# A change to a kernel

A Trainium2 kernel in Tile for eight cores. Each change is traced through the code before it is run; then its result is given, and at the end why.

## The inputs

From the reference program:

~~~python
D_MODEL = 1024
BATCH = 1
SEQ = 256
DEPTH = 1
N_META = 16
D_SSM = D_MODEL // 2
SSM_GROUP = 16
N_SSM_GROUPS = D_SSM // SSM_GROUP
SSM_STATE = 64
D_CONV = D_MODEL // 2
CONV_WIDTH = 31
N_EXPERTS = 32
TOP_K = 4
D_EXPERT = D_MODEL
SWIGLU_LIMIT = 7.0
SWIGLU_ALPHA = 1.702
RMS_EPS = 1e-6
LN_EPS = 1e-5
DT_MIN = 1e-3
DT_MAX = 1e-1
D_IN_PROJ = D_SSM + 2 * D_CONV + 2 * D_MODEL
kernel_name = "hybrid_s5_conformer_moe_block"
~~~

The reference program's inputs, by name, type and shape, before any split over the cores:

~~~text
x: bfloat16 [1, 256, 1024]
meta_tokens: bfloat16 [16, 1024]
norm_mix_g: bfloat16 [1, 1024]
w_in: bfloat16 [1, 1024, 3584]
ssm_a_re: bfloat16 [1, 32, 64]
ssm_a_im: bfloat16 [1, 32, 64]
ssm_log_dt: bfloat16 [1, 32]
ssm_b_re: bfloat16 [1, 32, 64, 16]
ssm_b_im: bfloat16 [1, 32, 64, 16]
ssm_c_re: bfloat16 [1, 32, 16, 64]
ssm_c_im: bfloat16 [1, 32, 16, 64]
ssm_d: bfloat16 [1, 512]
w_s5_lin: bfloat16 [1, 512, 1024]
w_s5_gate: bfloat16 [1, 512, 1024]
conv_dw_w: bfloat16 [1, 31, 1, 512]
conv_dw_b: bfloat16 [1, 512]
conv_ln_g: bfloat16 [1, 512]
conv_ln_b: bfloat16 [1, 512]
w_conv_out: bfloat16 [1, 512, 1024]
w_out: bfloat16 [1, 1024, 1024]
norm_ffn_g: bfloat16 [1, 1024]
router_w: bfloat16 [1, 1024, 32]
router_b: bfloat16 [1, 32]
w_gate_up: bfloat16 [1, 32, 1024, 2048]
b_gate_up: bfloat16 [1, 32, 2048]
w_down: bfloat16 [1, 32, 1024, 1024]
b_down: bfloat16 [1, 32, 1024]
norm_final_g: bfloat16 [1024]
~~~

## The kernel

This version passes the check below. Parts that the changes do not touch are left out, as marked.

~~~python
import math
from concourse import mybir
import concourse.bass as bass
BF = mybir.dt.bfloat16
F32 = mybir.dt.float32
U32 = mybir.dt.uint32
ACT = mybir.ActivationFunctionType
ALU = mybir.AluOpType
CORES = ("core_a", "core_b", "hbm")
GROUPS = [list(range(8))]
SYNC = mybir.DependencyInfo(mybir.DependencyClass.Sync, mybir.DependencyReason.DATA)
D = 1024
NM = 16
T = 272
RMS_EPS = 1e-6
LN_EPS = 1e-5
DEPTH = 4
SBUF_BYTES = 206 * 1024
class Arena:
    def __init__(self, pool):
        self.pool, self.live = pool, []
    def __call__(self, shape, dt, name, a=0, b=99, at=None):
# ... lines 23 to 34 left out
        t = self.pool.tile(shape, dt, name=name, offset=off)
# ... lines 36 to 51 left out
def kernel(tc, ins, outs):
    with tc.sbuf_pool(name="arena", bufs=1) as pool:
        _kernel(tc, ins, outs, Arena(pool))
def _kernel(tc, ins, outs, al):
    nc = tc.nc
    V, A, G, P, S = nc.vector, nc.scalar, nc.gpsimd, nc.tensor, nc.sync
    mm = P.matmul
    TT = G.tensor_tensor
    TS = G.tensor_scalar
    pid = nc.partition_id()
    X = mybir.AxisListType.X
# ... lines 63 to 65 left out
    def ps(shape, name, tag, dt=F32):
        return mps.tile(shape, dt, name=name, tag=tag, bufs=1 if tag == "v" else 2)
# ... lines 68 to 102 left out
    A.activation(out=warm[:, 0:1], in_=warm[:, 1:2], func=ACT.Exp)
    A.dma_start(out=aim_b[:], in_=ins["ssm_a_im"][0].rearrange("(s b) p -> (b p) s", s=2))
    A.dma_start(out=are_b[:], in_=ins["ssm_a_re"][0].rearrange("(s b) p -> (b p) s", s=2))
    A.dma_start(out=xm[:], in_=ins["meta_tokens"][:, :])
# ... lines 107 to 110 left out
        S.dma_start(out=ldt_b[64 * b:64 * b + 64, :], in_=src.to_broadcast([64, 2]))
# ... lines 112 to 114 left out
    first = [
        (xt[:, 0], ins["x"][0, 0:128, :]),
        (xt[:, 1], ins["x"][0, 128:256, :]),
        (wvu[:, :, 64:128], win[:, :, bass.ds(pid * 64, 64)]),
        (wvu[:, :, 0:64], win[:, :, bass.ds(pid * 64 + 512, 64)]),
        (wg[:], win[:, :, bass.ds(pid * 64 + 1024, 64)]),
# ... lines 121 to 124 left out
        S.dma_start(out=o, in_=i)
    gup, dnp, pieces, slot = {}, {}, [], {}
    def wload(t, src):
        d = S.dma_start(out=t, in_=src)
        if len(pieces) >= DEPTH:
            tc.add_manual_dep(d.ins, pieces[-DEPTH].ins.name, SYNC, reason="stream depth")
        pieces.append(d)
    def load_expert(e, a):
        i = 0
        def piece(name):
            nonlocal i
            t = al([128, 2, 512], BF, name, a + i // 8 * 2 if a else 0, 99, at=slot.get((e - 3, i)))
            slot[e, i] = al.last
            i += 1
            return t
# ... lines 140 to 155 left out
    def load_all(e, a):
        for _ in load_expert(e, a):
            pass
# ... lines 159 to 196 left out
    ET = mybir.EngineType
    with tc.manual_schedule(engines={ET.PE, ET.Activation, ET.DVE, ET.Pool}):
        env = _mixer(tc, locals())
    mixps.close()
    qs = tc.psum_pool(name="qs", bufs=1, reuse_waits="tile")
    with qs as qs:
        _experts(tc, ins, outs, al, qs, {**locals(), **env})
def _mixer(tc, e):
    nc, al, ps, ins = (e[n] for n in "nc al ps ins".split())
    V, A, G, P, mm, TT, TS, X = (e[n] for n in "V A G P mm TT TS X".split())
    mps = e["mps"]
    warm = e["warm"]
    (xt, xm, xm8, aim_b, are_b, ldt_b, gmix, bre, bim, wvu, wg, wga, wgb, craw, dsk, dwb, dwr, lng, lnb, grow, wlin,
     wgat, wcnv, wout, xo, rw_b, gfp, rb_b, cA, yA) = (e[n] for n in (
         "xt xm xm8 aim_b are_b ldt_b gmix bre bim wvu wg wga wgb craw dsk dwb dwr lng lnb grow wlin "
         "wgat wcnv wout xo rw_b gfp rb_b cA yA").split())
    def sm(name, b=3, n=2):
        return al([128, n], F32, name, 0, b)
# ... lines 215 to 220 left out
    wu = mps.tile([128, 302], F32, name="wu")
    def busy(n):
        for _ in range(n):
            mm(wu[:, 0:256], ones[:], onesb[:], start=True, stop=True)
    onesb = al([128, 256], BF, "onesb", 0, 7)
    V.memset(onesb[:], 0.0)
    busy(18)
    ident = al([128, 128], BF, "ident")
    identf = al([128, 128], F32, "identf")
    for t in (ident, identf):
        G.memset(t[:], 1.0)
        G.affine_select(out=t[:], in_=t[:], pattern=[[-1, 128]], compare_op=ALU.is_equal, fill=0.0,
# ... lines 233 to 235 left out
    iota_t = al([128, T], F32, "iota_t", 0, 1)
    G.iota(iota_t[:], pattern=[[1, T]], base=0, channel_multiplier=0, allow_small_or_imprecise_dtypes=True)
    nhalf = al([128, 3], F32, "nhalf")
    V.memset(nhalf[:], -0.5)
# ... lines 240 to 253 left out
    V.tensor_reduce(out=s16[:], in_=identf[:].rearrange("p (t a) -> p t a", a=8), op=ALU.add, axis=X)
    bcol = al([128, 2], BF, "bcol", 0, 6)
    sel = al([128, 32], BF, "sel")
    V.memset(sel[:], 0.0)
    with nc.allow_low_precision(reason="sums of one 1 and zeros"):
        V.tensor_reduce(out=bcol[:], in_=identf[:].rearrange("p (e a) -> p a e", a=32)[:, 0:2], op=ALU.add, axis=X)
        V.tensor_reduce(out=sel[:, 0:16], in_=identf[:].rearrange("p (r a) -> p a r", a=16), op=ALU.add, axis=X)
    id2 = al([128, 64], BF, "id2", 0, 2)
    V.tensor_add(id2[:], ident[:, 0:64], ident[:, 64:128])
    V.tensor_scalar(out=id2[:], in0=id2[:], scalar1=0.5, scalar2=None, op0=ALU.mult)
    nident = al([128, 128], BF, "nident", 0, 3)
    V.tensor_scalar(out=nident[:], in0=identf[:], scalar1=-1.0, scalar2=None, op0=ALU.mult)
    dt_, lamh, th, tnh, thr, tmp2, phi, decay, em1, om = (
        sm(n) for n in ("dt_", "lamh", "th", "tnh", "thr", "tmp2", "phi", "decay", "em1", "om"))
    MAGIC = 12582912.0
    C1 = 6.28125
    C2 = 2 * math.pi - C1
    TURN = 6.28318
    A.activation(out=dt_[:], in_=ldt_b[:], func=ACT.Exp)
    A.activation(out=warm[:, 0:1], in_=warm[:, 1:2], func=ACT.Silu)
    V.tensor_tensor(out=th[:], in0=aim_b[:], in1=dt_[:], op=ALU.mult)
    V.tensor_scalar(out=tmp2[:], in0=th[:], scalar1=1.0 / (2 * math.pi), scalar2=MAGIC, op0=ALU.mult, op1=ALU.add)
    V.tensor_scalar(out=tmp2[:], in0=tmp2[:], scalar1=-MAGIC, scalar2=None, op0=ALU.add)
    V.scalar_tensor_tensor(out=thr[:], in0=tmp2[:], scalar=-C1, in1=th[:], op0=ALU.mult, op1=ALU.add)
    V.scalar_tensor_tensor(out=thr[:], in0=tmp2[:], scalar=-C2, in1=thr[:], op0=ALU.mult, op1=ALU.add)
    V.tensor_scalar(out=thr[:], in0=thr[:], scalar1=3.1415925, scalar2=-3.1415925, op0=ALU.min, op1=ALU.max)
    V.tensor_scalar(out=phi[:], in0=thr[:], scalar1=1.0 / (2 * math.pi), scalar2=None, op0=ALU.mult)
    V.tensor_tensor(out=lamh[:], in0=are_b[:], in1=dt_[:], op=ALU.mult)
    sth, shf = sm("sth"), sm("shf")
    A.activation(out=sth[:], in_=thr[:], func=ACT.Sin)
    A.activation(out=shf[:], in_=thr[:], func=ACT.Sin, scale=0.5)
    A.activation(out=tnh[:], in_=lamh[:], func=ACT.Tanh, scale=0.5)
# ... lines 286 to 288 left out
        V.tensor_scalar(out=ang[:, s], in0=iota_t[:], scalar1=phi[:, s:s + 1], scalar2=None, op0=ALU.mult)
    jk = al([128, D], BF, "jk", 0, 1)
    jk2 = al([128, D], BF, "jk2", 0, 1)
    A.activation(out=jk[:], in_=xt[:, 0], func=ACT.Square, scale=1.0 / 32, accum_out=ss[:, 0:1])
    V.scalar_tensor_tensor(out=jk2[:], in0=xt[:, 1], scalar=1.0 / D, in1=xt[:, 1], op0=ALU.mult, op1=ALU.mult,
                           accum_out=ss[:, 1:2])
    sm8 = sm("sm8", 1, 1)
    V.scalar_tensor_tensor(out=jk2[:, 0:128], in0=xm8[:], scalar=1.0 / D, in1=xm8[:], op0=ALU.mult, op1=ALU.mult,
                           accum_out=sm8[:])
# ... lines 298 to 308 left out
    def transpose(k):
        pts[k] = pt = ps([128, T], "pt", "tp", BF)
        for j in range(2):
            P.transpose(pt[:, 16 + 128 * j:144 + 128 * j], xt[:, j, k::8], ident[:])
        P.transpose(pt[:, 0:16], xm[:, k::8], ident[0:16, 0:16])
    def evac(k):
        if k % 2:
            A.activation(out=hT[:, k], in_=pts[k][:], func=ACT.Copy, scale=gmf[:, k:k + 1])
        else:
            V.tensor_scalar(out=hT[:, k], in0=pts[k][:], scalar1=gmf[:, k:k + 1], scalar2=None, op0=ALU.mult)
    def project(k):
        mm(zvu[:], wvu[:, k], hT[:, k], start=(k == 0), stop=(k == 7))
        mm(zg[:], wg[:, k], hT[:, k], start=(k == 0), stop=(k == 7))
    transpose(0)
    transpose(1)
    pss = ps([16, 1], "pss", "v")
    mm(pss[:], s16[:], sm8[:], start=True, stop=True)
    V.tensor_copy(ss[0:16, 2:3], pss[:])
    V.tensor_scalar(out=rs[:], in0=ss[:], scalar1=RMS_EPS, scalar2=None, op0=ALU.add)
# ... lines 328 to 347 left out
        V.tensor_scalar(out=dgx[:, 16 + 128 * j:144 + 128 * j], in0=identf[:], scalar1=rs[:, j:j + 1], scalar2=None,
                        op0=ALU.mult)
    V.tensor_scalar(out=dgx[0:16, 0:16], in0=identf[0:16, 0:16], scalar1=rs[0:16, 2:3], scalar2=None, op0=ALU.mult)
# ... lines 351 to 353 left out
    prs = ps([128, T], "prs", "v")
    mm(prs[:, 16:272], onesf[:], dgx[:, 16:272], start=True, stop=True)
    mm(prs[:, 0:16], onesf[0:16], dgx[0:16, 0:16], start=True, stop=True)
    project(6)
    project(7)
    pd = ps([128, 16], "pd", "bu", BF)
    P.transpose(pd[:], dwr[:], ident[0:16, 0:16])
    pb = ps([128, 2, 2, 128], "pb", "bu", BF)
    for c in range(2):
        for s in range(2):
            P.transpose(pb[64:128, c, s, :], bx[:, c, s].rearrange("p g h -> p (g h)"), ident[:])
    dwp = al([128, 16], BF, "dwp", 0, 2)
    btl = al([128, 2, 2, 128], BF, "btl", 0, 3)
# ... lines 367 to 371 left out
        V.tensor_scalar(out=frc[:, s], in0=ang[:, s], scalar1=MAGIC, scalar2=None, op0=ALU.add)
        V.scalar_tensor_tensor(out=frc[:, s], in0=frc[:, s], scalar=-MAGIC, in1=ang[:, s], op0=ALU.add,
                               op1=ALU.subtract)
    rsb = al([128, T], F32, "rsb", 1, 4)
    A.copy(out=rsb[:], in_=prs[:])
    A.copy(out=btl[64:128], in_=pb[64:128])
    sinT = al([128, 2, T], BF, "sinT", 0, 3)
    cosT = al([128, 2, T], BF, "cosT", 0, 3)
    A.activation(out=sinT[:], in_=frc[:], func=ACT.Sin, scale=-TURN)
    A.activation(out=ang[:], in_=frc[:], func=ACT.Abs)
    vu = al([128, T], BF, "vu", 2, 3)
    zgs = al([64, T], F32, "zgs", 2, 3)
    sg = al([64, T], F32, "sg", 2, 3)
    bs = al([128, 2, 2, T], BF, "bs", 2, 3)
    nr, ni, q1, q2, q3, q4, den, ar, ai, cr, ci = (
# ... lines 387 to 390 left out
    V.tensor_scalar(out=om[:], in0=tnh[:], scalar1=-0.5, scalar2=0.5, op0=ALU.mult, op1=ALU.add)
    V.reciprocal(out=om[:], in_=om[:])
    V.reciprocal(out=den[:], in_=den[:])
    V.tensor_mul(em1[:], tnh[:], om[:])
    V.tensor_scalar(out=decay[:], in0=em1[:], scalar1=1.0, scalar2=None, op0=ALU.add)
    V.scalar_tensor_tensor(out=nr[:], in0=shf[:], scalar=-2.0, in1=shf[:], op0=ALU.mult, op1=ALU.mult)
    V.tensor_mul(zgs[:], zg[:], rsb[0:64])
    V.tensor_mul(vu[64:128], zvu[64:128], rsb[64:128])
    A.activation(out=sg[:], in_=zgs[:], func=ACT.Tanh, scale=0.5)
    pc = ps([128, 2, 64], "pc", "bu", BF)
    for c in range(2):
        for b in range(2):
            P.transpose(pc[64 * b:64 * b + 64, c, :], craw[:, c, :], ident[0:64, 0:64])
    cT = al([128, 2, 64], F32, "cT", 1, 3)
    A.copy(out=cT[:], in_=pc[:])
    zz = ps([128, 2, 256], "zz", "v")
    for k in range(8):
        mm(zz[:, 0], wga[:, k], hT[:, k, NM:T], start=(k == 0), stop=(k == 7))
    pbu = {}
    for c in range(2):
        for s in range(2):
            pbu[c, s] = p = ps([128, T], "pbu", "tp" if c else "bu")
            mm(p[:], btl[64:128, c, s, :], vu[64:128, :], start=True, stop=True)
    V.scalar_tensor_tensor(out=sg[:], in0=sg[:], scalar=1.0, in1=rsb[0:64], op0=ALU.add, op1=ALU.mult)
    V.tensor_tensor(out=c2[0:64, 30:302], in0=zvu[0:64, :], in1=sg[:], op=ALU.mult)
    V.tensor_copy(c2[64:128, 29:301], c2[0:64, 30:302])
    A.activation(out=cosT[:], in_=ang[:], func=ACT.Sin, scale=-TURN, bias=hpi[:])
    for c in range(2):
        for s in range(2):
            A.copy(out=bs[:, c, s], in_=pbu[c, s][:])
    tb = al([128, 4, 2, T], BF, "tb", 3, 3)
    wr = al([128, 2, T], BF, "wr", 3, 3)
# ... lines 423 to 429 left out
    V.tensor_scalar(out=dgd[64:128, :], in0=identf[64:128, 64:128], scalar1=dskf[64:128, :], scalar2=None,
                    op0=ALU.mult)
# ... lines 432 to 449 left out
    def cmul(o, c, i):
        TT(out=ctt[:, o].rearrange("p s (g h) -> p s g h", g=4),
           in0=cT[:, c].rearrange("p (g h) -> p g h", g=4).unsqueeze(1).to_broadcast([128, 2, 4, 16]),
           in1=cm[:, i].unsqueeze(3).to_broadcast([128, 2, 4, 16]), op=ALU.mult)
# ... lines 454 to 457 left out
    def rotate(i, s):
        pvs[i, s] = p = ps([128, T], "pvs", "bu")
        mm(p[:], ident[:], tb[:, 2 * i, s], start=True, stop=False)
        mm(p[:], (nident if i else ident)[:], tb[:, 2 * i + 1, s], start=False, stop=True)
    def scan(i, s):
        V.tensor_tensor_scan(out=(wi if i else wr)[:, s], data0=decay[:, s:s + 1].to_broadcast([128, T]),
                             data1=pvs[i, s][:], initial=0.0, op0=ALU.mult, op1=ALU.add)
    busy(6)
# ... lines 466 to 469 left out
    A.activation(out=exc[:], in_=cps[:], func=ACT.Identity, bias=dwbf[0:64])
    pat = dict(repeat="R (a k) f -> S (R a) k f", sizes={"k": 4})
    i1 = ex1.remote_dma_broadcast_einops(cA[:], exc[:], remote_sem=ex1.sems[0], **pat)
    A.activation(out=warm[:, 0:1], in_=warm[:, 1:2], func=ACT.Gelu)
# ... lines 474 to 485 left out
    yps = ps([128, 256], "yps", "v")
    mm(yps[64:128, :], dgd[64:128, :], vu[64:128, NM:T], start=True, stop=False)
    def back(i, s, last=False):
        c, w, tr = ((0, wr, cosT), (1, wi, sinT), (2, wr, sinT), (2, wi, cosT))[i]
        V.tensor_mul(pr[:, i, s], w[:, s, NM:T], tr[:, s, NM:T])
        return lambda: mm(yps[64:128, :], ctl[:, c, s, :], pr[:, i, s, :], start=False, stop=last)
    TT(out=ctl[:, 1], in0=ctt[:, 1], in1=ctt[:, 0], op=ALU.subtract)
    cmul(2, 0, 1)
# ... lines 494 to 504 left out
    for f in todo:
        f()
    todo = [back(1, 1), back(3, 1, True)]
    for f in todo:
        f()
    exy = al([128, 256], BF, "exy", 3, 4)
    A.activation(out=exy[64:128], in_=yps[64:128], func=ACT.Gelu)
    A.activation(out=warm[:, 0:1], in_=warm[:, 1:2], func=ACT.Silu)
    for o in (sga, sgb):
        A.activation(out=o[:], in_=o[:], func=ACT.Tanh, scale=0.5)
# ... lines 515 to 527 left out
        V.tensor_tensor(out=cen[:, k], in0=cA[:, k], in1=pm[:], op=ALU.subtract)
        A.activation(out=sq[:, k], in_=cen[:, k], func=ACT.Square)
    pwT = ps([128, 8, 128], "pwT", "bu", BF)
    for k in range(8):
        P.transpose(pwT[:, k, :], wout[:, k::8], ident[:])
    gffn = al([64, D], BF, "gffn", 4, 7)
    gfin = al([64, D], BF, "gfin", 4, 11)
    pgb = {}
    for h in range(2):
        pgb[h] = ps([64, 512], "pgb", "z")
        mm(pgb[h][:], ones[0:1, 0:64], grow[:, 0, 512 * h:512 * h + 512], start=True, stop=True)
    busy(4)
    pv = ps([128, 2], "pv", "tp")
# ... lines 541 to 543 left out
    V.tensor_scalar(out=sga[:], in0=sga[:], scalar1=0.25, scalar2=0.25, op0=ALU.mult, op1=ALU.add)
    V.tensor_scalar(out=sgb[:], in0=sgb[:], scalar1=0.5, scalar2=0.5, op0=ALU.mult, op1=ALU.add)
    lr = sm("lr", 4, 2)
    V.tensor_scalar(out=lr[:], in0=pv[:], scalar1=LN_EPS, scalar2=None, op0=ALU.add)
    TT(out=lr[:], in0=lr[:], in1=nhalf[:, 0:2], op=ALU.pow)
    woT = al([128, 8, 128], BF, "woT", 3, 4)
    A.copy(out=woT[:], in_=pwT[:])
    for h in range(2):
        A.copy(out=gffn[:, 512 * h:512 * h + 512], in_=pgb[h][:])
    pxo = ps([128, 8, 64], "pxo", "bu", BF)
    for k in range(8):
        P.transpose(pxo[:, k, :], xo[:, k::8], ident[0:64, 0:64])
    xoT = al([128, 8, 64], BF, "xoT", 3, 5)
    V.tensor_copy(xoT[:], pxo[:])
# ... lines 558 to 560 left out
        V.tensor_scalar(out=dgl[:, 128 * j:128 * j + 128], in0=identf[:], scalar1=lr[:, j:j + 1], scalar2=None,
                        op0=ALU.mult)
    plr = ps([128, 256], "plr", "tp")
    mm(plr[:], onesf[:], dgl[:], start=True, stop=True)
    cb = al([128, 4, 256], BF, "cb", 4, 5)
    for k in range(4):
        V.tensor_tensor(out=cen[:, k], in0=cen[:, k], in1=plr[:], op=ALU.mult)
    def silu(k):
        A.activation(out=cb[:, k], in_=cen[:, k], func=ACT.Silu, scale=lngf[:, k:k + 1], bias=lnbf[:, k:k + 1])
# ... lines 570 to 585 left out
    A.activation(out=sa2[:], in_=pa2[:], func=ACT.Tanh, scale=0.5)
# ... lines 587 to 589 left out
    for k in range(2):
        mm(pyb[:], wcnv[:, k], cb[:, k], start=(k == 0), stop=False)
    pw2 = ps([128, 32], "pw2", "v")
    for k in range(8):
        for i in range(2):
            mm(pw2[:], woT[:, k], rwh[:, i, k], start=(k + i == 0), stop=(k == 7 and i == 1))
    for k in range(2, 4):
        mm(pyb[:], wcnv[:, k], cb[:, k], start=False, stop=(k == 3))
    ma = al([128, 256], F32, "ma", 5, 5)
    mb = al([128, 256], F32, "mb", 5, 5)
    mrg = al([128, 256], BF, "mrg", 5, 5)
    w2 = al([128, 2, 32], BF, "w2", 4, 5)
    V.scalar_tensor_tensor(out=sa2[:], in0=sa2[:], scalar=1.0, in1=sga[:], op0=ALU.add, op1=ALU.mult)
    V.tensor_mul(ma[:], pa1[:], sa2[:])
    V.tensor_copy(w2[:, 0], pw2[:])
    V.tensor_tensor(out=w2[:, 1], in0=pw2[:], in1=w2[:, 0], op=ALU.subtract)
    ps2 = al([128, 2, D + 64], BF, "ps2", 5, 6)
    pos_, pll = {}, ps([128, 2, 32], "pll", "v")
    for j in range(2):
        tj = slice(128 * j, 128 * j + 128)
        V.tensor_mul(mb[:, tj], pyb[:, tj], sgb[:, tj])
        V.tensor_add(mrg[:, tj], ma[:, tj], mb[:, tj])
        for h in range(2):
            pos_[j, h] = po = ps([128, 512], "po", "z" if h else "bu")
            mm(po[:], mrg[:, tj], wout[:, 512 * h:512 * h + 512], start=True, stop=True)
        for i in range(2):
            mm(pll[:, j], mrg[:, tj], w2[:, i], start=(i == 0), stop=(i == 1))
    for j in range(2):
        A.copy(out=ps2[:, j, 512:1024], in_=pos_[j, 1][:])
        V.tensor_copy(ps2[:, j, 0:512], pos_[j, 0][:])
    V.tensor_copy(ps2[:, :, D:D + 32], pll[:])
    V.tensor_tensor(out=ps2[:, :, D + 32:D + 64], in0=pll[:], in1=ps2[:, :, D:D + 32], op=ALU.subtract)
    i3 = ex3.remote_dma_broadcast_einops(rx2[:], ps2[:], remote_sem=ex3.sems[0],
                                         rearrange="R (S a) j f -> S (R a) j f")
    A.activation(out=warm[:, 0:1], in_=warm[:, 1:2], func=ACT.Sigmoid)
# ... lines 625 to 630 left out
    for h in range(2):
        pgb[h] = ps([64, 512], "pgb", "z")
        mm(pgb[h][:], ones[0:1, 0:64], grow[:, 1, 512 * h:512 * h + 512], start=True, stop=True)
        A.copy(out=gfin[:, 512 * h:512 * h + 512], in_=pgb[h][:])
    bsel = al([128, 3, 128], BF, "bsel")
    G.tensor_copy(bsel[:, 0].rearrange("p (a b) -> p a b", a=2), bcol[:].unsqueeze(2).to_broadcast([128, 2, 64]))
    G.tensor_copy(bsel[:, 1:3], bcol[:].unsqueeze(2).to_broadcast([128, 2, 128]))
    rb = al([64, 32], F32, "rb", 4, 7)
    G.tensor_copy(rb[:], rb_b[:])
    m8b = al([64, 8], F32, "m8b", 3, 7)
    G.memset(m8b[:], 3.0e38)
    iota_d = al([128, 128], BF, "iota_d", 3, 99)
    G.iota(iota_d[:].rearrange("p (a b) -> p a b", a=2), pattern=[[0, 2], [1, 64]], base=0, channel_multiplier=0,
           allow_small_or_imprecise_dtypes=True)
    iota_c = al([128, 128], BF, "iota_c", 3, 99)
    G.iota(iota_c[:], pattern=[[1, 128]], base=0, channel_multiplier=0, allow_small_or_imprecise_dtypes=True)
    ustr = al([128, 128], BF, "ustr", 3, 99)
    G.memset(ustr[:], 1.0)
    G.affine_select(out=ustr[:], in_=ustr[:], pattern=[[1, 128]], compare_op=ALU.is_gt, fill=0.0,
                    base=0, channel_multiplier=-1)
    ex3.wait_inc(ex3.sems[0], i3, acquire=[rx2[:]])
    cc3.__exit__(None, None, None)
    hx = al([128, 2, D], BF, "hx", 4, 8)
    cx = al([128, 2, 34], BF, "cx", 4, 8)
    cc4 = tc.collective(replica_groups=GROUPS, shared_outs=[hx[:], cx[:]], sems=2)
    ex4 = cc4.__enter__()
    h2 = al([64, D], F32, "h2", 6, 99)
    hg = al([64, D], BF, "hg", 6, 7)
    s2 = al([64, 2], F32, "s2", 6, 7)
    jk3 = al([64, D], BF, "jk3", 6, 6)
    lg = al([64, 32], F32, "lg", 7, 7)
    s2r = al([64, 1], F32, "s2r", 6, 7)
    phs = []
    for h in range(2):
        ph = ps([64, 512], "ph", "bu")
        mm(ph[:], ident[0:64, 0:64], xo[:, 512 * h:512 * h + 512], start=True, stop=False)
        phs.append(ph)
    busy(10)
    pl = ps([64, 32], "pl", "tp")
    for h in range(2):
        hh = slice(512 * h, 512 * h + 512)
        for j in range(2):
            mm(phs[h][32 * j:32 * j + 32, :], sel[:], rx2[:, j, hh], start=False, stop=True)
        A.activation(out=jk3[:, hh], in_=phs[h][:], func=ACT.Square, scale=1.0 / 32, accum_out=s2[:, h:h + 1])
    for j in range(2):
# ... lines 676 to 679 left out
    V.tensor_scalar(out=s2r[:], in0=s2[:, 0:1], scalar1=s2[:, 1:2], scalar2=RMS_EPS, op0=ALU.add, op1=ALU.add)
# ... lines 681 to 683 left out
    for j in range(2):
        ia += ex4.remote_dma_broadcast_einops(hx[:, j, :], hg[32 * j:32 * j + 16, :], remote_sem=ex4.sems[0],
                                              repeat="R a f -> S (R a) f")
    V.scalar_tensor_tensor(out=lg[:], in0=lg[:], scalar=s2r[:], in1=rb[:], op0=ALU.mult, op1=ALU.add)
    m8 = al([64, 8], F32, "m8", 7, 7)
    V.max(out=m8[:], in_=lg[:])
    e2 = al([64, 32], F32, "e2", 7, 7)
    A.activation(out=e2[:], in_=lg[:], func=ACT.Sigmoid, scale=-1.0, bias=m8[:, 0:1])
    V.tensor_copy(m8b[:, 0:4], m8[:, 0:4])
    lgr = al([64, 32], F32, "lgr", 7, 7)
    V.match_replace(out=lgr[:], in_to_replace=m8b[:], in_values=lg[:], imm_value=-3.0e38)
# ... lines 695 to 703 left out
    for h in range(2):
        A.copy(out=h2[:, 512 * h:512 * h + 512], in_=phs[h][:])
    for j in range(2):
        ib += ex4.remote_dma_broadcast_einops(cx[:, j, :], cs[32 * j:32 * j + 16, :], remote_sem=ex4.sems[1],
                                              repeat="R a f -> S (R a) f")
    ex4.wait_inc(ex4.sems[0], ia, acquire=[hx[:]])
    ex4.wait_inc(ex4.sems[1], ib, acquire=[cx[:]])
    cc4.__exit__(None, None, None)
    return {n: v for n, v in locals().items() if n in (
        "hx cx ustr ones iota_d iota_c ident bsel sel h2 gfin nhalf".split())}
def _experts(tc, ins, outs, al, qs, env):
    nc = tc.nc
    V, A, G, P, S = nc.vector, nc.scalar, nc.gpsimd, nc.tensor, nc.sync
    mm = P.matmul
    TT = G.tensor_tensor
    (pid, hx, cx, ustr, ones, iota_d, iota_c, ident, bdn, bgr, bsel, sel, h2, gfin, nhalf, gup, dnp, load_all, load_expert) = (env[n] for n in (
         "pid hx cx ustr ones iota_d iota_c ident bdn bgr bsel sel h2 gfin nhalf gup dnp load_all load_expert").split())
    load_all(2, 4)
    ET = mybir.EngineType
    WORK = (ET.PE, ET.Activation, ET.DVE, ET.SP)
    BY_HAND = {ET.PE, ET.Activation, ET.DVE, ET.Pool}
    class Ring:
        def __init__(self, n, shape, dt, name):
            self.t, self.i = [al(shape, dt, f"{name}{i}", 8, 99) for i in range(n)], 0
        def __call__(self):
            self.i += 1
            return self.t[self.i % len(self.t)]
    cw = al([128, 2, 4], F32, "cw", 8, 99)
    s2c = al([128, 2], F32, "s2c", 8, 99)
    mk = al([128, 2, 4], BF, "mk", 8, 99)
    pos = al([128, 8], F32, "pos", 8, 99)
    pos128 = al([128, 8], F32, "pos128", 8, 99)
    pos64 = al([128, 8], F32, "pos64", 8, 99)
    cnt = al([1, 6], mybir.dt.int32, "cnt", 8, 99)
    cntf = al([1, 6], F32, "cntf", 8, 99)
    cwb = al([128, 2, 4], BF, "cwb", 8, 99)
    cwT = al([4, 2, 128], BF, "cwT", 8, 99)
    r_smt = Ring(2, [128, 2, 128], BF, "smt")
    r_scm = Ring(2, [128, 2, 128], BF, "scm")
    r_gt = Ring(2, [128, 512], BF, "gt")
    r_ut = Ring(2, [128, 512], BF, "ut")
    r_sg = Ring(2, [128, 512], BF, "sgm")
    r_act = Ring(2, [128, 512], BF, "act")
    r_yt = Ring(2, [128, 512], BF, "yt")
    main = [Ring(2, [128, 8, 64], BF, "xT"), Ring(3, [128, 2, 128], BF, "sct"), Ring(2, [128, 4, 128], BF, "aT")]
    over = [Ring(1, [128, 8, 64], BF, "xTo"), Ring(1, [128, 2, 128], BF, "scto"), Ring(1, [128, 4, 128], BF, "aTo")]
    o_smt, o_scm = al([128, 2, 128], BF, "o_smt", 8, 99), al([128, 2, 128], BF, "o_scm", 8, 99)
    rest = [Ring(1, [128, 8, 128], BF, "xTr"), Ring(1, [128, 2, 128], BF, "sctr"),
            Ring(1, [128, 2, 4, 128], BF, "aTr")]
    ot = [[qs.tile([128, 512], F32, name=f"ot{j}{h}") for h in range(2)] for j in range(2)]
    class Round:
        def __init__(self, e, ps, ring, weights=None):
            self.e, self.ps = e, ps
            self.gup, self.dnp = weights or (gup, dnp)
            self.xT, self.sct, self.aT = ring[0](), ring[1](), ring[2]()
            self.smt, self.scm = o_smt, o_scm
            self.act, self.yt, self.gt = {}, {}, {}
        def onehot(self):
            e = self.e
            for j in range(2):
                q = j * 4 + e
                V.tensor_scalar(out=self.smt[:, j], in0=iota_c[:], scalar1=self.ps[:, q:q + 1],
                                scalar2=s2c[:, j:j + 1], op0=ALU.is_equal, op1=ALU.mult)
        def weigh(self):
            e = self.e
            for j in range(2):
                q = j * 4 + e
                V.tensor_scalar(out=self.scm[:, j], in0=iota_c[:], scalar1=self.ps[:, q:q + 1],
                                scalar2=cw[:, j, e:e + 1], op0=ALU.is_equal, op1=ALU.mult)
        def gather(self, g):
            px = qs.tile([128, 4, 128], F32, name="px", tag="y")
            for k in range(4):
                for j in range(2):
                    mm(px[:, k], hx[:, j, 128 * (g * 4 + k):128 * (g * 4 + k) + 128], self.smt[:, j],
                       start=(j == 0), stop=(j == 1))
            A.copy(out=self.xT[:, 4 * g:4 * g + 4], in_=px[:])
        def weigh_t(self):
            pst = qs.tile([128, 2, 128], BF, name="pst", tag="t")
            for j in range(2):
                P.transpose(pst[:, j, :], self.scm[:, j], ident[:])
            V.tensor_copy(self.sct[:], pst[:])
        def gu(self, b, h):
            e = self.e
            p = qs.tile([128, 512], F32, name="pu" if h else "pg", tag="u" if h else "g")
            mm(p[:], bsel[32 * e:32 * e + 2, 1 + b, :], bgr[32 * e:32 * e + 2, h, :], start=True, stop=False)
            for k in range(8):
                mm(p[:], self.xT[:, k, :], self.gup[e, b, h, k // 2][:, k % 2, :], start=False, stop=(k == 7))
            return p
        def gate(self, b):
            pg = self.gu(b, 0)
            gt, sgm = self.gt[b] = r_gt(), r_sg()
            V.tensor_scalar(out=gt[:], in0=pg[:], scalar1=7.0, scalar2=None, op0=ALU.min)
            A.activation(out=sgm[:], in_=gt[:], func=ACT.Sigmoid, scale=1.702)
        def up(self, b):
            pu = self.gu(b, 1)
            gt, sgm = self.gt[b]
            ut, act = r_ut(), r_act()
            self.act[b] = act
            V.tensor_mul(gt[:], gt[:], sgm[:])
            V.tensor_scalar(out=ut[:], in0=pu[:], scalar1=7.0, scalar2=-7.0, op0=ALU.min, op1=ALU.max)
            V.scalar_tensor_tensor(out=act[:], in0=ut[:], scalar=1.0, in1=gt[:], op0=ALU.add, op1=ALU.mult)
        def turn(self, b):
            pt = qs.tile([128, 4, 128], BF, name="pt", tag="t")
            for q in range(4):
                P.transpose(pt[:, q, :], self.act[b][:, 128 * q:128 * q + 128], ident[:])
            V.tensor_copy(self.aT[:, b], pt[:])
        def down(self, h):
            py = qs.tile([128, 512], F32, name="py", tag="t" if h else "y")
            self.yt[h] = yt = r_yt()
            for m in range(8):
                mm(py[:], self.aT[:, m // 4, m % 4, :], self.dnp[self.e, h, m // 2][:, m % 2, :],
                   start=(m == 0), stop=(m == 7))
            A.copy(out=yt[:], in_=py[:])
        def scatter(self, h, last=False):
            for j in range(2):
                mm(ot[j][h][:], self.sct[:, j, :], self.yt[h][:], start=False, stop=last)
    class Half:
        def __init__(self, e, ps, ring):
            self.e, self.ps = e, ps
            self.xT, self.sct, self.aT = ring[0](), ring[1](), ring[2]()
            self.smt, self.scm = (r_smt(), r_scm()) if ring is main else (o_smt, o_scm)
        def onehot(self):
            e = self.e
            for j in range(2):
                q = j * 4 + e
                V.tensor_scalar(out=self.smt[:, j, 0:64], in0=iota_c[:, 0:64], scalar1=self.ps[:, q:q + 1],
                                scalar2=s2c[:, j:j + 1], op0=ALU.is_equal, op1=ALU.mult)
        def weigh(self):
            e = self.e
            for j in range(2):
                q = j * 4 + e
                V.tensor_scalar(out=self.scm[:, j], in0=iota_d[:], scalar1=self.ps[:, q:q + 1],
                                scalar2=cw[:, j, e:e + 1], op0=ALU.is_equal, op1=ALU.mult)
        def gather(self):
            px = qs.tile([128, 8, 64], F32, name="px", tag="y")
            for k in range(8):
                for j in range(2):
                    mm(px[:, k], hx[:, j, 128 * k:128 * k + 128], self.smt[:, j, 0:64], start=(j == 0), stop=(j == 1))
            A.copy(out=self.xT[:], in_=px[:])
        def weigh_t(self):
            pst = qs.tile([128, 2, 128], BF, name="pst", tag="t")
            for j in range(2):
                P.transpose(pst[:, j, :], self.scm[:, j], ident[:])
            V.tensor_copy(self.sct[:], pst[:])
        def gu(self, h):
            e = self.e
            p = qs.tile([128, 512], F32, name="pu" if h else "pg", tag="u" if h else "g")
            mm(p[:], bsel[32 * e:32 * e + 2, 0, :], bgr[32 * e:32 * e + 2, h, :], start=True, stop=False)
            for q in range(4):
                for k in (2 * q, 2 * q + 1):
                    for f in range(2):
                        mm(p[64 * f:64 * f + 64, :], self.xT[:, k, :], gup[e, f, h, q][:, k % 2, :],
                           start=False, stop=(k == 7))
            return p
        def gate(self):
            pg = self.gu(0)
            self.gt, self.sgm = r_gt(), r_sg()
            V.tensor_scalar(out=self.gt[:], in0=pg[:], scalar1=7.0, scalar2=None, op0=ALU.min)
            A.activation(out=self.sgm[:], in_=self.gt[:], func=ACT.Sigmoid, scale=1.702)
        def mulg(self):
            V.tensor_mul(self.gt[:], self.gt[:], self.sgm[:])
        def up(self):
            pu = self.gu(1)
            ut, self.act = r_ut(), r_act()
            V.tensor_scalar(out=ut[:], in0=pu[:], scalar1=7.0, scalar2=-7.0, op0=ALU.min, op1=ALU.max)
            V.scalar_tensor_tensor(out=self.act[:], in0=ut[:], scalar=1.0, in1=self.gt[:], op0=ALU.add, op1=ALU.mult)
        def turn(self):
            pt = qs.tile([128, 4, 128], BF, name="pt", tag="t")
            for q in range(4):
                P.transpose(pt[:, q, :], self.act[:, 128 * q:128 * q + 128], ident[:])
            V.tensor_copy(self.aT[:], pt[:])
        def down(self):
            py, self.yt = qs.tile([128, 512], F32, name="py", tag="y"), r_yt()
            for m in range(8):
                for h in range(2):
                    mm(py[64 * h:64 * h + 64, :], self.aT[:, m % 4, 64 * (m // 4):64 * (m // 4) + 64],
                       dnp[self.e, h, m // 2][:, m % 2, :], start=(m == 0), stop=(m == 7))
            A.copy(out=self.yt[:], in_=py[:])
        def scatter(self, last=False):
            for h in range(2):
                b = slice(64 * h, 64 * h + 64)
                for j in range(2):
                    mm(ot[j][h][:], self.sct[b, j, :], self.yt[b, :], start=False, stop=last)
    def beyond64(e):
        r = Half(e, pos64, over)
        r.onehot()
        r.weigh()
        r.gather()
        r.weigh_t()
        r.gate()
        r.mulg()
        r.up()
        r.turn()
        r.down()
        r.scatter()
    def beyond128(e, weights=None):
        r = Round(e, pos128, rest, weights)
        r.onehot()
        r.weigh()
        r.gather(0)
        r.gather(1)
        r.weigh_t()
        for b in range(2):
            r.gate(b)
            r.up(b)
        for b in range(2):
            r.turn(b)
        for h in range(2):
            r.down(h)
            r.scatter(h)
    rounds = [Half(e, pos, main) for e in range(4)]
    with tc.manual_schedule(engines=BY_HAND):
        V.tensor_copy(cw[:], cx[:, :, bass.ds(pid * 4, 4)])
        V.tensor_scalar(out=mk[:], in0=cw[:], scalar1=0.0, scalar2=None, op0=ALU.is_gt)
        pp = qs.tile([128, 12], F32, name="pp", tag="y")
        mm(pp[:, 0:4], ustr[:], mk[:, 0, :], start=True, stop=True)
        mm(pp[:, 4:8], ustr[:], mk[:, 1, :], start=True, stop=False)
        mm(pp[:, 4:8], ones[:], mk[:, 0, :], start=False, stop=True)
        mm(pp[:, 8:12], ones[:], mk[:, 0, :], start=True, stop=False)
        mm(pp[:, 8:12], ones[:], mk[:, 1, :], start=False, stop=True)
        V.tensor_scalar(out=pos[:], in0=mk[:].rearrange("p j e -> p (j e)"), scalar1=-4096.0, scalar2=4096.0,
                        op0=ALU.mult, op1=ALU.add)
        V.tensor_copy(s2c[:], cx[:, :, 32])
        V.tensor_add(pos[:], pos[:], pp[:, 0:8])
        V.tensor_copy(cntf[:, 0:4], pp[0:1, 8:12])
        r0, r1, r2, r3 = rounds
        r0.onehot()
        r0.gather()
        r0.weigh()
        V.tensor_copy(cnt[:, 0:4], cntf[:, 0:4])
        r0.weigh_t()
        V.tensor_copy(cwb[:], cw[:])
        r1.onehot()
        r1.weigh()
        V.tensor_reduce(out=cntf[:, 4:5], in_=cntf[:, 0:4], op=ALU.max, axis=mybir.AxisListType.X)
        V.tensor_scalar(out=cntf[:, 5:6], in0=cntf[:, 4:5], scalar1=128.0, scalar2=100.0, op0=ALU.is_gt, op1=ALU.mult)
        V.tensor_tensor(out=cntf[:, 5:6], in0=cntf[:, 5:6], in1=cntf[:, 3:4], op=ALU.max)
        V.tensor_copy(cnt[:, 4:6], cntf[:, 4:6])
        V.tensor_scalar(out=pos64[:], in0=pos[:], scalar1=-64.0, scalar2=None, op0=ALU.add)
        V.tensor_scalar(out=pos128[:], in0=pos[:], scalar1=-128.0, scalar2=None, op0=ALU.add)
        r0.gate()
        pcw = qs.tile([4, 2, 128], BF, name="pcw", tag="t")
        for j in range(2):
            P.transpose(pcw[:, j, :], cwb[:, j, :], ident[:])
        V.tensor_copy(cwT[:], pcw[:])
        r0.mulg()
        r0.up()
        r1.gather()
        r1.weigh_t()
        for j in range(2):
            for h in range(2):
                mm(ot[j][h][:], cwT[:, j, :], bdn[:, 512 * h:512 * h + 512], start=True, stop=False)
        r1.gate()
        r0.turn()
        r1.mulg()
        r1.up()
        r0.down()
        r2.onehot()
        r2.weigh()
    cv = [nc.values_load(cnt[0:1, e:e + 1], engines=WORK, min_val=0, max_val=256) for e in range(6)]
    with tc.If(cv[0] > 64):
        beyond64(0)
    load_all(3, 0)
    with tc.manual_schedule(engines=BY_HAND):
        r2.gather()
        r2.weigh_t()
        r0.scatter()
        r2.gate()
        r1.turn()
        r2.mulg()
        r2.up()
        r1.down()
        r3.onehot()
        r3.weigh()
        r3.gather()
        r3.weigh_t()
        r1.scatter()
    with tc.If(cv[1] > 64):
        beyond64(1)
    with tc.manual_schedule(engines=BY_HAND):
        r3.gate()
        r2.turn()
        r3.mulg()
        r2.down()
        r2.scatter()
    with tc.If(cv[2] > 64):
        beyond64(2)
    with tc.manual_schedule(engines=BY_HAND):
        r3.up()
        r3.turn()
    with tc.If(cv[5] > 64):
        beyond64(3)
        with tc.If(cv[4] > 128):
            for e in (1, 2, 3):
                with tc.If(cv[e] > 128):
                    beyond128(e)
            with tc.If(cv[0] > 128):
                for h in range(2):
                    for f in range(2):
                        for q in range(4):
                            c0 = h * 1024 + f * 512
                            S.dma_start(out=gup[1, f, h, q][:], in_=ins["w_gate_up"][0, 0].rearrange(
                                "(k p) n -> p k n", p=128)[:, 2 * q:2 * q + 2, c0:c0 + 512])
                for h in range(2):
                    for q in range(4):
                        S.dma_start(out=dnp[1, h, q][:], in_=ins["w_down"][0, 0].rearrange(
                            "(k p) n -> p k n", p=128)[:, 2 * q:2 * q + 2, 512 * h:512 * h + 512])
                beyond128(0, ({(0,) + k[1:]: t for k, t in gup.items() if k[0] == 1},
                              {(0,) + k[1:]: t for k, t in dnp.items() if k[0] == 1}))
    ps4 = al([128, 2, D], BF, "ps4", 10, 10)
    rx4 = al([128, 2, D], BF, "rx4", 10, 11)
    h3 = al([64, D], F32, "h3", 11, 11)
    s3 = al([64, 2], F32, "s3", 11, 11)
    jk4 = al([64, D], BF, "jk4", 11, 11)
    s3r = al([64, 1], F32, "s3r", 11, 11)
    fo = al([64, D], BF, "fo", 11, 11)
    fx = al([128, 2, D], BF, "fx", 10, 11)
    H = [slice(0, 512), slice(512, 1024)]
    with tc.manual_schedule(engines=BY_HAND):
        with tc.collective(replica_groups=GROUPS, shared_outs=[rx4[:]], sems=2) as cc:
            inc = []
            r3.down()
            r3.scatter(True)
            for h in range(2):
                A.copy(out=ps4[:, 0, H[h]], in_=ot[0][h][:])
                V.tensor_copy(ps4[:, 1, H[h]], ot[1][h][:])
                inc.append(cc.remote_dma_broadcast_einops(rx4[:, :, H[h]], ps4[:, :, H[h]], remote_sem=cc.sems[h],
                                                          rearrange="R (S a) j f -> S (R a) j f"))
            for h in range(2):
                cc.wait_inc(cc.sems[h], inc[h], acquire=[rx4[:, :, H[h]]])
                ph = qs.tile([64, 512], F32, name="ph4", tag="gu"[h])
                for j in range(2):
                    mm(ph[32 * j:32 * j + 32, :], sel[:], rx4[:, j, H[h]], start=True, stop=True)
                V.tensor_add(h3[:, H[h]], ph[:], h2[:, H[h]])
                A.activation(out=jk4[:, H[h]], in_=h3[:, H[h]], func=ACT.Square, scale=1.0 / 32,
                             accum_out=s3[:, h:h + 1])
                V.tensor_mul(h3[:, H[h]], h3[:, H[h]], gfin[:, H[h]])
        V.tensor_scalar(out=s3r[:], in0=s3[:, 0:1], scalar1=s3[:, 1:2], scalar2=RMS_EPS, op0=ALU.add, op1=ALU.add)
        TT(out=s3r[:], in0=s3r[:], in1=nhalf[0:64, 0:1], op=ALU.pow)
        with tc.collective(replica_groups=GROUPS, shared_outs=[fx[:]], sems=2) as cc:
            A.activation(out=fo[:, H[0]], in_=h3[:, H[0]], func=ACT.Copy, scale=s3r[:])
            V.tensor_scalar(out=fo[:, H[1]], in0=h3[:, H[1]], scalar1=s3r[:], scalar2=None, op0=ALU.mult)
            inc = [0, 0]
            for h in range(2):
# ... lines 1048 to 1055 left out
~~~

## The check

Each version is built for the chip and then run in the instruction-level simulator with its race detector on. The run must end, and the outputs must be finite and agree with the reference within bounds. A version can fail by a data race, a semaphore race, a deadlock, NaN or inf, wrong values, a read of memory that it has not written, or a refusal by the build. The simulator fills memory that was never written with NaN and refuses most reads of bytes that still belong to an earlier tile. Tile gives a tile its slot at its first write; tiles of one tag take their slots in the order in which the code first writes them, while other ready work may be reordered; a deadlock over slots is found when the kernel is built.

## Change 1, to the kernel above

~~~diff
--- before.py
+++ after.py
@@ -650,7 +650,7 @@
                     base=0, channel_multiplier=-1)
     ex3.wait_inc(ex3.sems[0], i3, acquire=[rx2[:]])
     cc3.__exit__(None, None, None)
-    hx = al([128, 2, D], BF, "hx", 4, 8)
+    hx = al([128, 2, D], BF, "hx", 4, 10)
     cx = al([128, 2, 34], BF, "cx", 4, 8)
     cc4 = tc.collective(replica_groups=GROUPS, shared_outs=[hx[:], cx[:]], sems=2)
     ex4 = cc4.__enter__()
@@ -734,8 +734,8 @@
     pos = al([128, 8], F32, "pos", 8, 99)
     pos128 = al([128, 8], F32, "pos128", 8, 99)
     pos64 = al([128, 8], F32, "pos64", 8, 99)
-    cnt = al([1, 6], mybir.dt.int32, "cnt", 8, 99)
-    cntf = al([1, 6], F32, "cntf", 8, 99)
+    cnt = al([1, 5], mybir.dt.int32, "cnt", 8, 99)
+    cntf = al([1, 5], F32, "cntf", 8, 99)
     cwb = al([128, 2, 4], BF, "cwb", 8, 99)
     cwT = al([4, 2, 128], BF, "cwT", 8, 99)
     r_smt = Ring(2, [128, 2, 128], BF, "smt")
@@ -747,7 +747,9 @@
     r_yt = Ring(2, [128, 512], BF, "yt")
     main = [Ring(2, [128, 8, 64], BF, "xT"), Ring(3, [128, 2, 128], BF, "sct"), Ring(2, [128, 4, 128], BF, "aT")]
     over = [Ring(1, [128, 8, 64], BF, "xTo"), Ring(1, [128, 2, 128], BF, "scto"), Ring(1, [128, 4, 128], BF, "aTo")]
+    zrow = al([1, 128], BF, "zrow", 8, 99)
     o_smt, o_scm = al([128, 2, 128], BF, "o_smt", 8, 99), al([128, 2, 128], BF, "o_scm", 8, 99)
+    o_tiles = [o_smt, o_scm] + [al([128, 512], BF, f"o_{n}", 8, 99) for n in "gt sg ut act yt".split()]
     rest = [Ring(1, [128, 8, 128], BF, "xTr"), Ring(1, [128, 2, 128], BF, "sctr"),
             Ring(1, [128, 2, 4, 128], BF, "aTr")]
     ot = [[qs.tile([128, 512], F32, name=f"ot{j}{h}") for h in range(2)] for j in range(2)]
@@ -821,7 +823,8 @@
         def __init__(self, e, ps, ring):
             self.e, self.ps = e, ps
             self.xT, self.sct, self.aT = ring[0](), ring[1](), ring[2]()
-            self.smt, self.scm = (r_smt(), r_scm()) if ring is main else (o_smt, o_scm)
+            self.smt, self.scm, self.gt, self.sgm, self.ut, self.act, self.yt = (
+                [r() for r in (r_smt, r_scm, r_gt, r_sg, r_ut, r_act, r_yt)] if ring is main else o_tiles)
         def onehot(self):
             e = self.e
             for j in range(2):
@@ -857,14 +860,13 @@
             return p
         def gate(self):
             pg = self.gu(0)
-            self.gt, self.sgm = r_gt(), r_sg()
             V.tensor_scalar(out=self.gt[:], in0=pg[:], scalar1=7.0, scalar2=None, op0=ALU.min)
             A.activation(out=self.sgm[:], in_=self.gt[:], func=ACT.Sigmoid, scale=1.702)
         def mulg(self):
             V.tensor_mul(self.gt[:], self.gt[:], self.sgm[:])
         def up(self):
             pu = self.gu(1)
-            ut, self.act = r_ut(), r_act()
+            ut = self.ut
             V.tensor_scalar(out=ut[:], in0=pu[:], scalar1=7.0, scalar2=-7.0, op0=ALU.min, op1=ALU.max)
             V.scalar_tensor_tensor(out=self.act[:], in0=ut[:], scalar=1.0, in1=self.gt[:], op0=ALU.add, op1=ALU.mult)
         def turn(self):
@@ -873,7 +875,7 @@
                 P.transpose(pt[:, q, :], self.act[:, 128 * q:128 * q + 128], ident[:])
             V.tensor_copy(self.aT[:], pt[:])
         def down(self):
-            py, self.yt = qs.tile([128, 512], F32, name="py", tag="y"), r_yt()
+            py = qs.tile([128, 512], F32, name="py", tag="y")
             for m in range(8):
                 for h in range(2):
                     mm(py[64 * h:64 * h + 64, :], self.aT[:, m % 4, 64 * (m // 4):64 * (m // 4) + 64],
@@ -884,18 +886,6 @@
                 b = slice(64 * h, 64 * h + 64)
                 for j in range(2):
                     mm(ot[j][h][:], self.sct[b, j, :], self.yt[b, :], start=False, stop=last)
-    def beyond64(e):
-        r = Half(e, pos64, over)
-        r.onehot()
-        r.weigh()
-        r.gather()
-        r.weigh_t()
-        r.gate()
-        r.mulg()
-        r.up()
-        r.turn()
-        r.down()
-        r.scatter()
     def beyond128(e, weights=None):
         r = Round(e, pos128, rest, weights)
         r.onehot()
@@ -936,9 +926,8 @@
         r1.onehot()
         r1.weigh()
         V.tensor_reduce(out=cntf[:, 4:5], in_=cntf[:, 0:4], op=ALU.max, axis=mybir.AxisListType.X)
-        V.tensor_scalar(out=cntf[:, 5:6], in0=cntf[:, 4:5], scalar1=128.0, scalar2=100.0, op0=ALU.is_gt, op1=ALU.mult)
-        V.tensor_tensor(out=cntf[:, 5:6], in0=cntf[:, 5:6], in1=cntf[:, 3:4], op=ALU.max)
-        V.tensor_copy(cnt[:, 4:6], cntf[:, 4:6])
+        V.tensor_copy(cnt[:, 4:5], cntf[:, 4:5])
+        V.memset(zrow[:], 0.0)
         V.tensor_scalar(out=pos64[:], in0=pos[:], scalar1=-64.0, scalar2=None, op0=ALU.add)
         V.tensor_scalar(out=pos128[:], in0=pos[:], scalar1=-128.0, scalar2=None, op0=ALU.add)
         r0.gate()
@@ -960,57 +949,133 @@
         r0.down()
         r2.onehot()
         r2.weigh()
-    cv = [nc.values_load(cnt[0:1, e:e + 1], engines=WORK, min_val=0, max_val=256) for e in range(6)]
-    with tc.If(cv[0] > 64):
-        beyond64(0)
+    cv = [nc.values_load(cnt[0:1, e:e + 1], engines=WORK, min_val=0, max_val=256) for e in range(5)]
+    def first(o):
+        o.onehot()
+        o.weigh()
+        o.gather()
+        o.weigh_t()
+    with tc.If(cv[0] > 64) as br:
+        with tc.manual_schedule(engines=BY_HAND):
+            o = Half(0, pos64, over)
+            first(o)
+            r0.scatter()
+            o.gate()
+            r1.turn()
+            o.mulg()
+            o.up()
+            r1.down()
+            r2.gather()
+            r2.weigh_t()
+            o.turn()
+            r1.scatter()
+            o.down()
+            r2.gate()
+            r2.mulg()
+            o.scatter()
+    with br.Else():
+        with tc.manual_schedule(engines=BY_HAND):
+            r2.gather()
+            r2.weigh_t()
+            r1.turn()
+            r0.scatter()
+            r2.gate()
+            r1.down()
+            r2.mulg()
+            r1.scatter()
     load_all(3, 0)
     with tc.manual_schedule(engines=BY_HAND):
-        r2.gather()
-        r2.weigh_t()
-        r0.scatter()
-        r2.gate()
-        r1.turn()
-        r2.mulg()
         r2.up()
-        r1.down()
         r3.onehot()
         r3.weigh()
         r3.gather()
         r3.weigh_t()
-        r1.scatter()
-    with tc.If(cv[1] > 64):
-        beyond64(1)
-    with tc.manual_schedule(engines=BY_HAND):
-        r3.gate()
-        r2.turn()
-        r3.mulg()
-        r2.down()
-        r2.scatter()
-    with tc.If(cv[2] > 64):
-        beyond64(2)
-    with tc.manual_schedule(engines=BY_HAND):
-        r3.up()
-        r3.turn()
-    with tc.If(cv[5] > 64):
-        beyond64(3)
-        with tc.If(cv[4] > 128):
-            for e in (1, 2, 3):
-                with tc.If(cv[e] > 128):
-                    beyond128(e)
-            with tc.If(cv[0] > 128):
-                for h in range(2):
-                    for f in range(2):
-                        for q in range(4):
-                            c0 = h * 1024 + f * 512
-                            S.dma_start(out=gup[1, f, h, q][:], in_=ins["w_gate_up"][0, 0].rearrange(
-                                "(k p) n -> p k n", p=128)[:, 2 * q:2 * q + 2, c0:c0 + 512])
-                for h in range(2):
+    with tc.If(cv[1] > 64) as br:
+        with tc.manual_schedule(engines=BY_HAND):
+            o = Half(1, pos64, over)
+            first(o)
+            o.gate()
+            r2.turn()
+            o.mulg()
+            o.up()
+            r2.down()
+            o.turn()
+            r2.scatter()
+            o.down()
+            r3.gate()
+            r3.mulg()
+            o.scatter()
+    with br.Else():
+        with tc.manual_schedule(engines=BY_HAND):
+            r2.turn()
+            r3.gate()
+            r3.mulg()
+            r2.down()
+            r2.scatter()
+    with tc.If(cv[2] > 64) as br:
+        with tc.manual_schedule(engines=BY_HAND):
+            o = Half(2, pos64, over)
+            first(o)
+            o.gate()
+            o.mulg()
+            o.up()
+            r3.up()
+            o.turn()
+            o.down()
+            o.scatter()
+    with br.Else():
+        with tc.manual_schedule(engines=BY_HAND):
+            r3.up()
+    with tc.If(cv[3] > 64) as br:
+        with tc.manual_schedule(engines=BY_HAND):
+            o = Half(3, pos64, over)
+            first(o)
+            o.gate()
+            r3.turn()
+            o.mulg()
+            o.up()
+            r3.down()
+            o.turn()
+            r3.scatter()
+            o.down()
+            o.scatter()
+    with br.Else():
+        with tc.manual_schedule(engines=BY_HAND):
+            r3.turn()
+            r3.down()
+            r3.scatter()
+    ps4 = al([128, 2, D], BF, "ps4", 10, 10)
+    H = [slice(0, 512), slice(512, 1024)]
+    for j in range(2):
+        for h in range(2):
+            mm(ot[j][h][:, 0:2], zrow[:], zrow[:, 0:2], start=False, stop=True)
+    for h in range(2):
+        A.copy(out=ps4[:, 0, H[h]], in_=ot[0][h][:])
+        V.tensor_copy(ps4[:, 1, H[h]], ot[1][h][:])
+    with tc.If(cv[4] > 128):
+        for j in range(2):
+            for h in range(2):
+                mm(ot[j][h][:], ident[:], ps4[:, j, H[h]], start=True, stop=False)
+        for e in (1, 2, 3):
+            with tc.If(cv[e] > 128):
+                beyond128(e)
+        with tc.If(cv[0] > 128):
+            for h in range(2):
+                for f in range(2):
                     for q in range(4):
-                        S.dma_start(out=dnp[1, h, q][:], in_=ins["w_down"][0, 0].rearrange(
-                            "(k p) n -> p k n", p=128)[:, 2 * q:2 * q + 2, 512 * h:512 * h + 512])
-                beyond128(0, ({(0,) + k[1:]: t for k, t in gup.items() if k[0] == 1},
-                              {(0,) + k[1:]: t for k, t in dnp.items() if k[0] == 1}))
-    ps4 = al([128, 2, D], BF, "ps4", 10, 10)
+                        c0 = h * 1024 + f * 512
+                        S.dma_start(out=gup[1, f, h, q][:], in_=ins["w_gate_up"][0, 0].rearrange(
+                            "(k p) n -> p k n", p=128)[:, 2 * q:2 * q + 2, c0:c0 + 512])
+            for h in range(2):
+                for q in range(4):
+                    S.dma_start(out=dnp[1, h, q][:], in_=ins["w_down"][0, 0].rearrange(
+                        "(k p) n -> p k n", p=128)[:, 2 * q:2 * q + 2, 512 * h:512 * h + 512])
+            beyond128(0, ({(0,) + k[1:]: t for k, t in gup.items() if k[0] == 1},
+                          {(0,) + k[1:]: t for k, t in dnp.items() if k[0] == 1}))
+        for j in range(2):
+            for h in range(2):
+                mm(ot[j][h][:, 0:2], zrow[:], zrow[:, 0:2], start=False, stop=True)
+                V.tensor_copy(ps4[:, j, H[h]], ot[j][h][:])
     rx4 = al([128, 2, D], BF, "rx4", 10, 11)
     h3 = al([64, D], F32, "h3", 11, 11)
     s3 = al([64, 2], F32, "s3", 11, 11)
@@ -1018,15 +1083,10 @@
     s3r = al([64, 1], F32, "s3r", 11, 11)
     fo = al([64, D], BF, "fo", 11, 11)
     fx = al([128, 2, D], BF, "fx", 10, 11)
-    H = [slice(0, 512), slice(512, 1024)]
     with tc.manual_schedule(engines=BY_HAND):
         with tc.collective(replica_groups=GROUPS, shared_outs=[rx4[:]], sems=2) as cc:
             inc = []
-            r3.down()
-            r3.scatter(True)
             for h in range(2):
-                A.copy(out=ps4[:, 0, H[h]], in_=ot[0][h][:])
-                V.tensor_copy(ps4[:, 1, H[h]], ot[1][h][:])
                 inc.append(cc.remote_dma_broadcast_einops(rx4[:, :, H[h]], ps4[:, :, H[h]], remote_sem=cc.sems[h],
                                                           rearrange="R (S a) j f -> S (R a) j f"))
             for h in range(2):
~~~

### Trace

1. Hunks in order.
 - `hx` lifetime goes from 4..8 to 4..10.
 - `cnt` and `cntf` shrink to [1, 5].
 - New tiles: `zrow` [1,128] BF and five `o_*` tiles [128,512] BF.
 - `Half.__init__` now takes all seven scratch tiles, from the rings or from `o_tiles`; `gate`, `up` and `down` lose their ring calls.
 - `beyond64` goes.
 - The count code loses column 5 and gains `V.memset(zrow[:], 0.0)`.
 - The If blocks gain Else arms, and the If arms interleave an overflow half `o` with r0..r3 (tags y, t, g, u).
 - `ps4` is filled before the `cv[4] > 128` block, after four `zrow` matmuls into the `ot` banks. The block reloads `ot` from `ps4` and rewrites `ps4`.
 - The collective loses `r3.down()`, `r3.scatter(True)` and the copies.

2. `hx`. `beyond128` reads `hx` after `ps4` (10..10) is now written. With `hx` ending at 8, `ps4` could have lain over it; 10 closes that. `cx` (to 8) is read only by the `cw` and `s2c` copies, before that point. `bgr` is also read in `beyond128`, but its allocation is left out, so its lifetime stays open.

3. Counts. `cnt[:, 0:4]` is written from `cntf[:, 0:4]` and `cnt[:, 4:5]` from the maximum. `range(5)` reads columns 0..4 only. `cv[3]` replaces the old combined column 5. All are written before `values_load`.

4. Space, in bytes per partition, from printed shapes.
 - Weights: 24 pieces × 2048 × 3 experts = 147456, expert 3 reusing expert 0's slots.
 - Weights aside, `h2` 4096, `gfin` 2048; printed constants about 2400; `bdn` and `bgr`, if 2048 each, 4096.
 - Rings, `over`, `o_smt`/`o_scm` and `rest`: 26112; small tiles about 800.
 - Subtotal near 187000.
 - Phase 11 adds `rx4`, `fx`, `h3` (4096 each), `jk4`, `fo` (2048 each) and small ones: about 16450.
 - Phase 10 now adds `ps4`, `rx4`, `fx`, `hx`: 16384.
 - New permanent tiles add 5 × 1024 + 256 = 5376.
 - Both phases reach about 208800 of 210944. Tight; constants allocated in the omitted lines are not counted, so the total cannot be closed either way.

5. Ring slots. `Ring.__call__` increments first, so with two slots r0 gets t[1], r1 t[0], r2 t[1], r3 t[0]. Does a later round overwrite live data?
 - r2 `gt` shares r0's: `r0.up()` precedes `r2.gate()`.
 - r2 `act`: `r0.turn()` is earlier than `r2.up()`.
 - r2 `yt`: `r0.scatter()` is in both arms of the first If, before `r2.down()`.
 - r3 `yt` shares r1's: `r1.scatter()` is in both arms.
 - `sct` has three slots, so r3 shares r0's: `r3.weigh_t()` follows the block holding `r0.scatter()`.
 - `aT` and `xT`: r0's readers end before r2 writes, and r1's before r3.
 The seven names match seven entries of `o_tiles`. No clash.

6. Each arm's work. Arm 0 runs r2 gather/weigh_t/gate/mulg, r0 scatter and r1 turn/down/scatter both ways. Arm 1: r2 turn/down/scatter and r3 gate/mulg both ways. Arm 2: `r3.up()`. Arm 3: r3 turn/down/scatter. Nothing is lost or doubled.

7. Slots and deadlock. Tags y, t, u, g hold one bank each beside the four `ot` banks: eight. In arm 0 tag y goes `o` px, r1 py, r2 px, `o` py; each is evacuated by the `A.copy` written immediately after it. Tag t goes `o` pst, r1 pt, r2 pst, `o` pt, each followed by `V.tensor_copy`. Each tile of these tags is evacuated before the next one is written, and the engines in `BY_HAND` follow program order, so no cycle forms. No PSUM tile other than `ot` crosses a block.

8. Expert weights. `load_all(3, 0)` overwrites expert 0's slots after the arm that reads them. In `beyond128(0)` the reload goes into expert 1's tiles, after expert 1's own call. Sound.

9. Reload of `ot`. `mm(ot[j][h][:], ident[:], ps4[:, j, H[h]], start=True, stop=False)` has BF operands, K=128, N=512: one bank, overwritten with the rounded sum. The rounds then add. Values hold, apart from a BF rounding that the old code also applied to `ps4` at the end. The `ps4` rewrite after this read is an ordinary tracked hazard.

10. The `zrow` matmuls: `mm(ot[j][h][:, 0:2], zrow[:], zrow[:, 0:2], start=False, stop=True)`. Operands are [1,128] and [1,2], zeroed by VectorE earlier, so the values add zero. What precedes them on TensorE? Arm 3 ends, in either arm, with a `scatter`. Its loop takes `b = slice(64 * h, 64 * h + 64)`: h=0 uses partitions 0..63 into `ot[0][0]`, `ot[1][0]`; h=1 uses partitions 64..127 into `ot[0][1]`, `ot[1][1]`. The last two instructions are therefore 512-column matmuls from the upper row tile.

11. The four `zrow` matmuls follow with operands at partition 0, K=1, the lowest row group, in the order `ot[0][0]`, `ot[0][1]`, `ot[1][0]`, `ot[1][1]`. Does anything hold them back? Their operands are long ready, and their row group is disjoint from 64..127. The Trainium skill's TensorE page has matmuls in distinct row groups run concurrently, with starts about 4 ns apart. A 512-column matmul streams about 213 ns warm; four two-column ones at about 25 ns each fit inside it, unless the block's branch costs more. If these two run concurrently as well, the write to `ot[1][1]` from row tile 0 could overlap the scatter's write from row tile 64 to the same bank and quadrants.

12. Is queue order enough? The Trainium skill's PSUM page says different row tiles may not access one bank at the same time, that software must synchronise them, and that two writes from different row tiles of one tiling mode into one bank and quadrant raise a collision. Tile gives two TensorE instructions queue order only, so it adds no wait to this pair. The end of an If is not shown to wait for TensorE.

13. Earlier code for comparison. The bias matmul (K=4, row 0) into `ot[j][1]` is separated from the first upper-tile scatter by K=128 matmuls, which span all rows. Every `Half` scatter keeps `ot[j][1]` on the upper tile. The old tail read `ot` straight after scatter. The pair in step 11 is therefore new. Inside the `cv[4]` block the `zrow` matmuls follow K=128 scatters that cover their rows, so no overlap arises there.

14. Collective. `ps4` is written before the transfers read it, and the waits on `cc.sems[h]` stay with their increments. No semaphore loses a partner.

15. Weighing. Values, slots, counts and rings close. Open are the tight space and the `bgr` lifetime, both resting on unprinted lines. The only suspicion left from printed lines is the pair of row tiles on `ot[0][1]` and `ot[1][1]`, to which Tile adds no wait, met whichever arm is taken. Whether the race detector models row tiles is not shown. The forecast is a PSUM bank conflict, with a pass quite possible if TensorE order is taken as sufficient.

Verdict before the run: it fails with a data race (chance of passing: 44 in 100).

### Result

The version passed the check.

## Why change 1 passed

A near version deadlocked:

~~~text
concourse.bass_interp.DeadlockException: Deadlock detected!
Tile ps4_2136 (needed by I-2141, InstTensorCopy from kernel.py::1053) is waiting for a slot of tag 'offset=167936 bytes=4096 bufs=1 align_bytes=32' of pool 'arena' (bufs=1); all of that tag's slots are held by hx_864.
If the tiles on a line above must be live at the same time, raise bufs= for their tag or give some of them another tag.
If tiles on the same bytes must be live at the same time, give one of them other bytes, for example with offset= or a larger ring window.
[cut]
~~~

From that version to this one:

~~~diff
--- before.py
+++ after.py
@@ -651,5 +651,5 @@
     ex3.wait_inc(ex3.sems[0], i3, acquire=[rx2[:]])
     cc3.__exit__(None, None, None)
-    hx = al([128, 2, D], BF, "hx", 4, 8)
+    hx = al([128, 2, D], BF, "hx", 4, 10)
     cx = al([128, 2, 34], BF, "cx", 4, 8)
     cc4 = tc.collective(replica_groups=GROUPS, shared_outs=[hx[:], cx[:]], sems=2)
~~~

The place that could most easily have broken is the early fill of `ps4`. `hx` is read by `gather` in every half and again in `beyond128`, which now runs after `A.copy(out=ps4[:, 0, H[h]], in_=ot[0][h][:])` and after `V.tensor_copy(ps4[:, 1, H[h]], ot[1][h][:])`. The line that keeps it right is `hx = al([128, 2, D], BF, "hx", 4, 10)`: `ps4` is `al(..., "ps4", 10, 10)`, so the two intervals overlap at 10 and the arena may not give them the same bytes.

The near version had 8 there. Its message says that `ps4` waits for the slot at `offset=167936 bytes=4096`, which `hx` holds. 4096 bytes is 2 × 1024 bf16, the size of both tiles. The tensor copy into `ps4` needs those bytes, while `hx` still has readers in `beyond128`, written later in the code and themselves behind the `ps4` reload `mm(ot[j][h][:], ident[:], ps4[:, j, H[h]], start=True, stop=False)`. The message names only the tiles; in the printed code the only reads of `hx` after that copy are those in `beyond128`.

The deciding rule is that a tile written before another's last reader must not share its bytes when that reader stands behind the write. It comes from the message and the lifetimes in the code. In the old kernel `ps4` was first written after `beyond128`, so 8 was enough.

The trace in hindsight. The forecast was wrong. Step 2 had the deciding place right. Step 12 states a rule about the chip; step 15 and the verdict turned it into a checker failure, although step 15 admitted that nothing showed the detector modelling row tiles. The passing version still has the pair of steps 10 and 11: a scatter with `self.sct[b, j, :]` on partitions 64 to 127, then `mm(ot[j][h][:, 0:2], zrow[:], zrow[:, 0:2], ...)` from partition 0 into the same bank. The PSUM page gives its measured collision for different row tiles of one tiling mode, while here K is 64 and 1; whether they overlap on a chip is not run.

Step 13 is right that K=128 scatters precede the `zrow` matmuls inside the block: `cv[4]` is the largest of the four counts, so whenever the block runs at least one `beyond128` runs too. Step 7's "No PSUM tile other than `ot` crosses a block" holds. Step 4's subtotal rests on an assumed size for `bdn` and `bgr`; the build found room. Step 9 missed a rounding: when the block runs, the sum is rounded to bf16 before the reload and again at the rewrite of `ps4`, where the old code rounded once.

To carry over. When a change moves a tile's first write ahead of a block, check that every tile read in that block has a lifetime reaching the new write. Forecast a collision between row tiles only where both writes are of one tiling mode, as the PSUM page states it.
